# A change to a kernel

A Trainium2 kernel in raw Bass. Each change is traced through the code before it is run; then its result is given, and at the end why.

## The inputs

From the reference program:

~~~python
D_MODEL = 2048
BATCH = 1
SEQ = 256
DEPTH = 1
N_META = 16
GRID_W = 64
ROW_WIN = 8
COL_WIN = 16
NA_HEAD_DIM = 64
NA_WIDTH = D_MODEL // 2
NA_HEADS = NA_WIDTH // NA_HEAD_DIM
SSM_WIDTH = D_MODEL // 2
SSM_GROUP = 16
SSM_GROUPS = SSM_WIDTH // SSM_GROUP
SSM_STATE = 64
DT_MIN = 1e-3
DT_MAX = 1e-1
D_FF = ((8 * D_MODEL // 3 + 255) // 256) * 256
CONV_W = 3
RMS_EPS = 1e-6
IN_SPLITS = [NA_WIDTH, 2 * NA_WIDTH, 3 * NA_WIDTH, 3 * NA_WIDTH + SSM_WIDTH,
             3 * NA_WIDTH + SSM_WIDTH + D_MODEL]
IN_COLS = 3 * NA_WIDTH + SSM_WIDTH + 2 * D_MODEL
kernel_name = "hybrid_natten_s5_convffn_encoder"
_drawn_inputs = setup_inputs
def setup_inputs(seed: int = 0) -> dict:
    key = jax.random.key(seed)
    ks = jax.random.split(key, 24)
    f32 = jnp.float32
    G, N, C = SSM_GROUPS, SSM_STATE, SSM_GROUP
    def nrm(k, shape, scale):
        return jax.random.normal(k, shape, f32) * scale
    n_idx = jnp.arange(N, dtype=f32)
    lam_re = -0.5 + 0.01 * jax.random.normal(ks[5], (DEPTH, 2, G, N), f32)
    lam_im = math.pi * n_idx + 0.01 * jax.random.normal(ks[6], (DEPTH, 2, G, N), f32)
    log_step = jax.random.uniform(ks[7], (DEPTH, 2, G), f32, math.log(DT_MIN), math.log(DT_MAX))
    b_scale = (2.0 * C) ** -0.5
    c_scale = (2.0 * N) ** -0.5
    return {
        "x": nrm(ks[0], (BATCH, SEQ, D_MODEL), 1.0),
        "meta_tokens": nrm(ks[1], (N_META, D_MODEL), 1.0),
        "norm1_g": 1.0 + nrm(ks[2], (DEPTH, D_MODEL), 0.02),
        "w_in": nrm(ks[3], (DEPTH, D_MODEL, IN_COLS), D_MODEL ** -0.5),
        "na_rpb": nrm(ks[4], (DEPTH, NA_HEADS, 2 * ROW_WIN - 1, 2 * COL_WIN - 1), 0.02),
        "ssm_lam_re": lam_re,
        "ssm_lam_im": lam_im,
        "ssm_log_step": log_step,
        "ssm_b_re": nrm(ks[8], (DEPTH, 2, G, N, C), b_scale),
        "ssm_b_im": nrm(ks[9], (DEPTH, 2, G, N, C), b_scale),
        "ssm_c_re": nrm(ks[10], (DEPTH, 2, G, C, N), c_scale),
        "ssm_c_im": nrm(ks[11], (DEPTH, 2, G, C, N), c_scale),
        "ssm_d": nrm(ks[12], (DEPTH, SSM_WIDTH), 1.0),
        "w_glu": nrm(ks[13], (DEPTH, SSM_WIDTH, SSM_WIDTH), SSM_WIDTH ** -0.5),
        "w_proj_na": nrm(ks[14], (DEPTH, NA_WIDTH, D_MODEL), NA_WIDTH ** -0.5),
        "w_proj_ssm": nrm(ks[15], (DEPTH, SSM_WIDTH, D_MODEL), SSM_WIDTH ** -0.5),
        "w_out": nrm(ks[16], (DEPTH, D_MODEL, D_MODEL), D_MODEL ** -0.5),
        "norm2_g": 1.0 + nrm(ks[17], (DEPTH, D_MODEL), 0.02),
        "w_up": nrm(ks[18], (DEPTH, D_MODEL, 2 * D_FF), D_MODEL ** -0.5),
        "conv_w": nrm(ks[19], (DEPTH, CONV_W, D_FF), CONV_W ** -0.5),
        "conv_b": nrm(ks[20], (DEPTH, D_FF), 0.01),
        "w_down": nrm(ks[21], (DEPTH, D_FF, D_MODEL), D_FF ** -0.5),
        "final_g": 1.0 + nrm(ks[22], (D_MODEL,), 0.02),
    }
def setup_inputs(seed=0):
    import zlib
    import numpy as np
    out = dict(_drawn_inputs(seed))
    spreads = {}
    factors = {'norm1_g': 8.0,
     'na_rpb': 23.808,
     'ssm_lam_re': 64.0,
     'ssm_lam_im': 27.286,
     'ssm_log_step': 25.911,
     'ssm_b_re': 39.76,
     'ssm_b_im': 39.432,
     'ssm_c_re': 39.392,
     'ssm_c_im': 39.568,
     'norm2_g': 3.647,
     'conv_b': 23.946,
     'final_g': 7.971}
    for name, (base, spread) in spreads.items():
        noise = np.random.default_rng([zlib.crc32(name.encode()), seed]).standard_normal(out[name].shape)
        drawn = base * np.exp(spread * noise) if base else spread * noise
        out[name] = __import__('jax').numpy.asarray(drawn.astype(out[name].dtype))
    for name, factor in factors.items():
        out[name] = (out[name] * factor).astype(out[name].dtype)
    return out
~~~

## The kernel

This version passes the check below. Parts that the changes do not touch are left out, as marked.

~~~python
import math
from contextlib import ExitStack
import numpy as np
import concourse.bass as bass
from concourse import mybir
D_MODEL = 2048
SEQ = 256
N_META = 16
GRID_W = 64
ROW_WIN = 8
COL_WIN = 16
DH = 64
HEADS = (D_MODEL // 2) // DH
HALF = D_MODEL // 2
GROUP = 16
GROUPS = HALF // GROUP
STATE = 64
D_FF = ((8 * D_MODEL // 3 + 255) // 256) * 256
EPS = 1e-6
SEED = 4
DIRS = 2
P = 128
L = N_META + SEQ
LIVE = N_META - 2
NL = L - LIVE
KT = D_MODEL // P
KH = HALF // P
FT = D_FF // P
DEPTH = 4
UNIT = 1024
CB = 256
UKT = UNIT // CB
G_SCAN = 6
G_SSM = 2
G_ATT = 2 * KT // 2 - G_SCAN - G_SSM
# ... lines 36 to 41 stand in the diff
PPU = PAIRS // (4 * G_SSM)
GRID_ROWS = SEQ // GRID_W
# ... lines 44 to 55 left out
def encoder_block(nc, x, meta, norm1_g, w_in, rpb, lam_re, lam_im, log_step, b_re, b_im, c_re, c_im,
                  ssm_d, w_glu, w_proj_na, w_proj_ssm, w_out, norm2_g, w_up, conv_w, conv_b, w_down,
                  final_g, out):
    F = mybir.dt.float32
    R = mybir.dt.float32r
# ... lines 61 to 63 left out
    ds = bass.ds
# ... lines 65 to 71 left out
    with ctx:
        def sem(name):
            return ctx.enter_context(nc.semaphore(name))
        base = (nc.sbuf_base + 31) // 32 * 32
        cursor = [base]
        def keep(name, shape, dt=F):
            t = nc.alloc_sbuf_tensor_at(name, shape, dt, offset=cursor[0])
            cursor[0] += (int(np.prod(shape[1:])) * 4 + 31) // 32 * 32
            return t
# ... lines 81 to 83 left out
        hnh = keep("act_hi", [P, KT, L], R)
        hnl = keep("act_lo", [P, KT, L], R)
        o_tr = cursor[0]
        tr = keep("norm_ring", [P, DEPTH, L])
# ... lines 88 to 93 stand in the diff
        gains = keep("gains", [P, 2 * KT])
# ... lines 95 to 100 stand in the diff
            return nc.alloc_sbuf_tensor_at(name, shape, dt, offset=arena + off)
        xtok = at("x_tokens", 0, [P, 3, D_MODEL])
        X = at("scan_states", 0, [P, NCH + 1, 2 * DIRS, PAIRS])
        gate_ssm = at("gate_ssm", 0, [P, KT, NL])
        ygh = at("gelu_hi", 16512, [P, KH, NL], R)
        ygl = at("gelu_lo", 16512 + 8256, [P, KH, NL], R)
        o_y = 35328
        yT = at("y_ssm", o_y, [P, KH, L])
        x0T = at("x_feature_major", o_y, [P, KT, L])
        braw = at("b_raw", 24576, [P, 2, DIRS * PAIRS, GROUP])
        o_u = o_y + KH * L * 4
        U = at("u_chunks", o_u, [P, PAIRS, NCH])
        stg = at("qkv_stage", o_u + 8704, [P, 2, 2, L])
        vst = at("v_stage", o_u + 8704 + 4352, [P, 3, CB])
# ... lines 115 to 118 left out
        BB = at("b_bar", o_p, [P, DIRS * PAIRS, 3, GROUP])
        CC = at("c_slots", o_p + 12288, [P, DIRS * PAIRS, 3, GROUP])
# ... lines 121 to 123 left out
        o_r = o_p + 32256
        cnat = at("c_rows", o_r, [P, DIRS, KH, 2, STATE])
# ... lines 126 to 134 left out
        t1p = at("t1_p", o_r, [P, 320])
        t2p = at("t2_p", o_r + 1280, [P, 320])
# ... lines 137 to 150 stand in the diff
        vs = at("v_ring", o_a + 4256, [P, 2, 3, P])
        bi = at("bias_ring", o_a + 7328, [P, 4, EWIN, GRID_W])
        S = at("scores", o_a + 13472, [P, 2, 2, L])
# ... lines 154 to 169 left out
        xT = at("xT", o_x, [P, KT, L])
# ... lines 171 to 174 left out
        ps = ctx.enter_context(nc.psum_tensor("ps", [P, 8, 512], F))
        s_x = [sem(f"x_loaded_{h}") for h in range(2)]
        s_gain = sem("gains_loaded")
        s_gtp = sem("gains_transposed")
        s_gcp = sem("gains_copied")
        s_par = sem("params_loaded")
        s_fg = sem("final_gain_loaded")
        s_raw = [sem(f"unit_loaded_{i}") for i in range(DEPTH)]
        s_hi = sem("unit_hi_made")
        s_lo = sem("unit_split")
# ... lines 185 to 197 stand in the diff
        s_xre = sem("xT_reloaded")
        s_rows = sem("rows_ready")
        s_ptp = sem("params_transposed")
        s_pcp = sem("params_copied")
        s_pd = sem("param_step_dve")
# ... lines 203 to 205 left out
        s_u = sem("u_chunks_ready")
        s_kev = sem("qkv_block_copied")
        s_kst = sem("qk_stored")
        s_vtd = sem("v_block_copied")
        s_vtp = sem("v_transposed")
        s_vcp = sem("v_copied")
        s_vst = sem("v_stored")
        s_wd = sem("w_fwd_made")
        s_wp = sem("w_bwd_made")
        s_wtp = sem("w_transposed")
        s_wts = sem("w_copied")
        s_sps = sem("chunk_inputs_summed")
        s_ssb = sem("chunk_inputs_copied")
        s_scan = sem("scan_done")
        s_bz = sem("b_masked_zeroed")
        s_bb = sem("b_masked_filled")
        s_gd = sem("g_fwd_made")
        s_gp = sem("g_bwd_made")
        s_kps = sem("kernel_summed")
        s_tm = sem("toeplitz_copied")
        s_yps = sem("y_summed")
        s_ysb = sem("y_copied")
        s_ysa = sem("y_copied_by_act")
# ... lines 229 to 237 left out
        s_nm = sem("row_max_ready")
# ... lines 239 to 241 left out
        s_ptsb = sem("probs_copied")
        s_pv = sem("pv_summed")
        s_ah = sem("attn_hi_made")
        s_al = sem("attn_lo_made")
# ... lines 246 to 254 left out
        s_g = sem("gates_made")
# ... lines 256 to 260 left out
        s_mx = sem("mix_made")
        s_mh = sem("mix_hi_made")
        s_ml = sem("mix_lo_made")
        s_h1 = sem("h1_block_added")
# ... lines 265 to 267 left out
        s_ge = sem("hidden_gelu_made")
        s_fm = sem("hidden_made")
        s_fh = sem("hidden_hi_made")
        s_fl = sem("hidden_lo_made")
# ... lines 272 to 279 left out
        U_U, U_V, U_K, U_Q, U_G = 0, 16, 32, 48, 64
# ... lines 281 to 286 left out
        ITERS_IN = 2
# ... lines 288 to 352 left out
        def hi_unit(act, base_u, k):
            act.wait_ge(s_raw[k % DEPTH], base_u * 4 + 16 * (k // DEPTH + 1))
            if not (isinstance(base_u, int) and base_u + k < DEPTH):
                act.wait_ge(s_used, base_u + (k - DEPTH + 1))
            act.activation(slot(whi, k), slot(raw, k), ACT.Copy).then_inc(s_hi, 1)
        def lo_unit(pool, base_u, k):
            pool.wait_ge(s_hi, base_u + (k + 1))
            pool.tensor_tensor(slot(wlo, k), slot(raw, k), slot(whi, k).bitcast(F), ALU.subtract).then_inc(s_lo, 1)
        def split_loop(eng, unit, first, iters, per):
# ... lines 362 to 374 stand in the diff
            full = [P, 2, n, GROUP]
            a = t1[:, 0:4 * n * GROUP].rearrange("p (q r n c) -> p q r n c", q=2, r=2, c=GROUP)
# ... lines 377 to 387 left out
        def w_make(eng, pair, sl, d, t1, t2):
            return matrices(eng, Wn, pwW, BB, 1, 0, pair, sl, d, t1, t2)
        def g_make(eng, pair, sl, d, t1, t2):
            return matrices(eng, Gn, pwG, CC, 0, 1, pair, sl, d, t1, t2)
        def y_copy(copy, eng, p, i, k, half, done):
            eng.wait_ge(s_yps, p + (k + 1 + SEED))
            b = k % PB
            for j in range(half * CHUNK // 2, (half + 1) * CHUNK // 2):
                dst = yT[32 * b:32 * b + 32, ds(i + k // PB, 1), :].rearrange("p a (c j) -> p j (a c)", j=CHUNK)[:, j, :]
                last = copy(dst, ps[32 * j:32 * j + 32, 6 + k % 2, 0:NCH])
# ... lines 398 to 404 stand in the diff
            pool.memset(padt[:, :], 0.0)
            pool.drain()
            pool.affine_select(out=ident[:, :], in_=ident[:, :], compare_op=ALU.not_equal, fill=1.0,
                               base=0, pattern=[[-1, P]], channel_multiplier=1).then_inc(s_const, 1)
# ... lines 409 to 416 left out
            for r in range(QROWS):
                m = mask[r * GRID_W:(r + 1) * GRID_W, COL_WIN:GRID_W]
                pool.affine_select(out=m, in_=m, compare_op=ALU.is_ge, fill=MASKED,
# ... lines 420 to 429 stand in the diff
                           rpb[0, :, ROW_WIN - GRID_ROWS:ROW_WIN - GRID_ROWS + DROWS, :]).then_inc(s_pad2, 16)
            split_loop(pool, lo_unit, U_U, ITERS_IN, 8)
            split_loop(pool, lo_unit, U_V, ITERS_IN - 1, 8)
            def w_bwd(p, k):
# ... lines 434 to 444 stand in the diff
                lo_unit(pool, U_K - 8 + DEPTH, k)
            with pool.Fori(0, ITERS_IN - 1) as i:
# ... lines 447 to 485 left out
            split_loop(pool, lo_unit, U_PROJ, 4, 8)
            split_loop(pool, lo_unit, U_OUT, 4, 8)
            split_loop(pool, lo_unit, U_UP, FT // 4, 16)
# ... lines 489 to 525 stand in the diff
            act.dma_start(drow[:, :], ssm_d[0].rearrange("(q c) -> q c", q=PAIRS)).then_inc(s_par, 16)
            for n in range(3):
# ... lines 528 to 555 stand in the diff
            act.wait_ge(s_pcp, 2)
# ... lines 557 to 559 left out
            act.activation(v(9), v(7), ACT.Sin, scale=0.5).then_inc(s_pa, 1)
            for d in range(DIRS):
                for q in range(2):
                    n = 2 * d + q
                    act.wait_ge(s_ctp, n + 1)
                    for h in range(2):
                        hs = slice(64 * h, 64 * h + 64)
                        for sl, part, sign in ((0, 0, 1.0), (1, 1, -1.0), (2, 0, -1.0)):
                            src = ps[64 * part:64 * part + 64, 4 + n, :].rearrange("p (q g c) -> p q g c", g=2, c=GROUP)
                            last = act.activation(CC[hs, d * PAIRS + 16 * q:d * PAIRS + 16 * (q + 1), sl, :],
                                                  src[:, :, h, :], ACT.Copy, scale=sign)
                    last.then_inc(s_ccp, 1)
            def v_copy(i, k, start):
                act.wait_ge(s_vtp, 2 * i + (k + 1 + SEED))
# ... lines 574 to 583 stand in the diff
                              vst[:, 0:2, :]).then_inc(s_vst, 16)
                act.dma_start(v_d[2 * P:L, ds(col, CB)], vst[0:N_META, 2, :]).then_inc(s_vst, 16)
# ... lines 586 to 605 left out
            def wt_copy(p, k):
                act.wait_ge(s_wtp, p + (k + 1 + SEED))
                act.wait_ge(s_sps, p + (k - 1 + SEED))
                act.activation(WT[:, k % 2, :, :].rearrange("p a b -> p (a b)"), ps[:, 4 + k % 2, :], ACT.Copy)\
                   .then_inc(s_wts, 1)
            def k_blocks(i, start):
                for k in range(8):
                    wt_copy(16 * i, 2 * k)
# ... lines 614 to 620 stand in the diff
                        store_block(i, k // 4, L, 0, k_d, km, N_META)
            k_blocks(0, True)
            with act.Fori(1, ITERS_IN) as i:
                k_blocks(i, False)
            with act.Fori(0, ITERS_IN) as i:
# ... lines 626 to 644 stand in the diff
                    src = BB[hs, :, 1:3, :].rearrange("p (d q) r c -> p d q r c", d=DIRS)[:, :, ds(p + k, 1), :, :]
                    last = act.activation(Bm[hs, k % GSLOTS, :, :, GROUP * h:GROUP * (h + 1)],
                                          src.rearrange("p d q r c -> p d (q r) c"), ACT.Copy)
                last.then_inc(s_bb, 1)
            act.wait_ge(s_bz, 1)
# ... lines 650 to 662 left out
            def tm_block(i, last):
                for k in range(4):
                    for n in range(PPU * k, PPU * (k + 1), 2):
                        for pair in (n, n + 1):
                            tm_copy(4 * PPU * i, pair)
                            if not (last and pair >= 4 * PPU - GSLOTS):
                                b_copy(4 * PPU * i, pair + GSLOTS)
# ... lines 670 to 676 stand in the diff
            def att_load(b, j):
# ... lines 678 to 681 left out
                act.dma_start(vs[0:N_META, j, 2, :], v_d[2 * P:L, ds(b * P, P)]).then_inc(s_qkv[j], 16)
# ... lines 683 to 704 left out
            def att_iteration(i, start, last):
                for k in range(4):
# ... lines 707 to 710 left out
                    if k % 2 == 0 and (k or not start):
                        att_hi(i, k // 2 - 1)
# ... lines 713 to 720 stand in the diff
            act.wait_ge(s_vst, 16 * 8)
            act.wait_ge(s_ysb, PAIRS + SEED)
# ... lines 723 to 764 left out
            for i in range(4):
                for k in range(2):
                    for n in range(4):
                        hi_unit(act, (U_OUT + DEPTH) + 8 * i, 4 * k + n)
                    act.wait_ge(s_h1, 2 * i + (k + 1 + SEED))
                    for m in range(2):
                        tile = 4 * i + (2 * k + m)
                        act.activation(hnh[:, ds(tile, 1), 0:NL].rearrange("p k n -> p (k n)"),
                                       xT[:, ds(tile, 1), LIVE:L].rearrange("p k n -> p (k n)"), ACT.Copy,
# ... lines 774 to 780 stand in the diff
                for k in range(2):
# ... lines 782 to 805 left out
            for n in range(KT // 2):
                act.wait_ge(s_ot, n + 1)
                act.activation(sqt[:, n % 2, :], ps[:, n, :], ACT.Square, accum_out=fin[:, 0, n:n + 1]).then_inc(s_sum, 1)
                act.drain()
            act.wait_ge(s_var, 3)
            act.activation(fin[:, 1, 4:6], fin[:, 1, 2:4], ACT.Sqrt).then_inc(s_sd, 1)
            act.wait_ge(s_rs, 1)
# ... lines 813 to 840 stand in the diff
            dve.wait_ge(s_ptp, 1)
# ... lines 842 to 936 left out
            dve.nop().then_inc(s_pd, 1)
# ... lines 938 to 944 stand in the diff
                dst = X[:, 1:NCH + 1, :, ds(p + k, 1)].rearrange("p c r q -> p (r q) c")
                src = ps[:, 6 + k % 2, 0:4 * NCH].rearrange("p (r c) -> p r c", c=NCH)
                dve.tensor_copy(dst[:, 0:2, :], src[:, 0:2, :])
                dve.tensor_copy(dst[:, 2:4, :], src[:, 2:4, ::-1]).then_inc(s_ssb, 1)
            dve.wait_ge(s_bz, 1)
            w_fwd(0, 0)
            w_fwd(0, 2)
            def in_block(i, last):
                for k in range(0, 8, 2):
                    s_copy(8 * i, k)
                    s_copy(8 * i, k + 1)
                    if not (last and k >= 8 - WSLOTS):
# ... lines 957 to 966 stand in the diff
            parts = ps[:, 4, 2 * half:4 * half].rearrange("p (o d r q) -> p d o r q", o=2, d=DIRS, r=2)
            def scan_step(c):
                here = X[:, c, :, :].rearrange("p r q -> p (r q)").unsqueeze(1).to_broadcast([P, 2, half])
                after = X[:, c + 1, :, :].rearrange("p (d r) q -> p d r q", d=DIRS)
                dve.tensor_tensor(prod, here, step, ALU.mult)
                for r in range(2):
                    dve.drain()
                    dve.tensor_tensor(after, after, parts[:, :, :, r, :], ALU.add)
                dve.drain()
# ... lines 976 to 991 stand in the diff
            dve.tensor_scalar(smf, ps[0:2, 2:4, 0:P], SCALE, None, ALU.mult)
# ... lines 993 to 1004 left out
            def out_block(i, last):
                for k in range(0, 4 * PPU, 2):
                    for n in (k, k + 1):
                        y_copy(dve.tensor_copy, dve, 4 * PPU * i, 4 * PPU // PB * i, n, 0, s_ysb)
                    if not (last and k >= 4 * PPU - GSLOTS):
# ... lines 1010 to 1019 stand in the diff
                dve.wait_ge(s_ptps, 4 * i + (k - 1 + SEED))
# ... lines 1021 to 1044 left out
            def att_iteration(i, start):
                for k in range(4):
                    att_scores(i, k)
                    if start and k == 0:
                        dve.wait_ge(s_ysa, PAIRS + SEED)
                        dve.wait_ge(s_ygh, 1)
                        dve.tensor_tensor(ygl[:, :, :], yT[:, :, LIVE:L], ygh[:, :, :].bitcast(F), ALU.subtract).then_inc(s_ygl, 1)
# ... lines 1052 to 1057 stand in the diff
            att_lo(HEADS // 4 - 1, 1)
            dve.wait_ge(s_m8, 1)
            dve.tensor_tensor(anl[:, :, 0:2], ps[:, 3, 0:2 * KH].rearrange("p (b t) -> p b t", t=2),
                              anh[:, :, 0:2].bitcast(F), ALU.subtract).then_inc(s_mal, 1)
# ... lines 1062 to 1162 left out
        def _(pe):
# ... lines 1164 to 1166 left out
            def half_unit(base_u, k, q, units, m, xh, xl, lo, n, bank):
                if m == 0:
                    pe.wait_ge(s_lo, base_u + (k + 1))
                for t in range(UKT):
                    kt = q * UKT + t
                    cols = slice(t * CB + m * P, t * CB + (m + 1) * P)
                    o = ps[:, bank, 0:n]
                    low = xl[kt // KH][:, kt % KH, lo:lo + n] if isinstance(xl, tuple) else xl[:, kt, lo:lo + n]
                    mm(o, slot(whi, k)[:, cols], xh[:, kt, lo:lo + n], start=kt == 0, stop=False)
                    mm(o, slot(whi, k)[:, cols], low, start=False, stop=False)
                    ins = mm(o, slot(wlo, k)[:, cols], xh[:, kt, lo:lo + n], start=False, stop=kt == units * UKT - 1)
                if m == 1:
                    ins.then_inc(s_used, 1)
            def product(base_u, k0, units, xh, xl, lo, n, banks, split_before=None, split=s_nl):
                for q in range(units):
                    if split_before is not None:
# ... lines 1183 to 1213 stand in the diff
            for n in range(2):
                nc.tensor.transpose(ps[:, 7, 48 + 88 * n:48 + 88 * (n + 1)], crow[:, n, :], ident[0:88, 0:88])
# ... lines 1216 to 1407 left out
            with pe.Fori(0, 4) as i:
                for k in range(2):
                    pe.wait_ge(s_mx, 4 * i + (2 * k - 2 + SEED))
                    product(U_PROJ + 8 * i, 4 * k, 2, anh, anl, 0, NL, (4 * k, 4 * k + 1))
                    pe.wait_ge(s_zl, KH)
                    product(U_PROJ + 8 * i, 4 * k + 2, 2, zh, zl, 0, NL, (4 * k + 2, 4 * k + 3))
            def out_blocks(i, start):
                for k in range(2):
                    pe.wait_ge(s_h1, 2 * i + (k - 1 + SEED))
# ... lines 1417 to 1428 stand in the diff
                    pe.wait_ge(s_fm, 4 * i + (2 * k - 2 + SEED))
                    product(U_UP + 16 * i, 8 * k, 4, hnh, hnl, 0, NL, (4 * k, 4 * k + 1), KT + SEED)
                    product(U_UP + 16 * i, 8 * k + 4, 4, hnh, hnl, 2, SEQ, (4 * k + 2, 4 * k + 3))
            def down(base_u, kt, k, first, final):
                pe.wait_ge(s_lo, base_u + (k + 1))
# ... lines 1434 to 1462 left out
def kernel(**inputs):
# ... lines 1464 to 1469 left out
    for name in _INS:
        a = _np.ascontiguousarray(inputs[name])
        arrays[f"in_{name}"] = a
        args.append(nc.dram_tensor(f"in_{name}", a.shape, _mybir.dt.from_np(a.dtype), kind="ExternalInput").ap())
    args.append(nc.dram_tensor("out_h", (1, SEQ, D_MODEL), _mybir.dt.float32, kind="ExternalOutput").ap())
# ... lines 1475 to 1477 left out
~~~

## The check

Each version is built for the chip and then run in the instruction-level simulator with its race detector on. The run must end, and the outputs must be finite and agree with the reference within bounds. A version can fail by a data race, a semaphore race, a deadlock, NaN or inf, wrong values, a read of memory that it has not written, or a refusal by the build. The simulator fills memory that was never written with NaN and refuses most reads of bytes that still belong to an earlier tile. The race detector takes semaphore waits and drains, with what follows from them, as order. Queue order serves between TensorE's matmuls and transposes, except in the row-tile case below; on another engine it does not order a compute instruction's write after an earlier compute instruction's read, whatever the distance. It also counts as data races, when nothing orders them, two engines on one PSUM bank and 32-partition quadrant, reads included; two matmuls from different row tiles of one tiling mode into one bank and quadrant; and two Pool instructions in which different Q7 cores both read or both write the same 16 partitions, the cores being counted from each operand's start partition. A wait on an engine's compute instruction covers its earlier compute instructions. Most reads of SBUF or PSUM bytes last written under another tensor's name are refused, padding included.

## Change 1, to the kernel above

~~~diff
--- before.py
+++ after.py
@@ -36,6 +36,7 @@
 CHUNK = 4
 NCH = L // CHUNK
 PAIRS = GROUPS // 2
+SCAN_STEPS = 9
 WSLOTS = 4
 GSLOTS = 4
 PB = P // (2 * GROUP)
@@ -88,6 +89,8 @@
         vm = nc.alloc_sbuf_tensor_at("v_meta", [N_META, KH, P], F, offset=o_tr)
         o_sq = cursor[0]
         sq = keep("square_ring", [P, 2, L])
+        dg = nc.alloc_sbuf_tensor_at("scale_diagonals", [P, 3, P], F, offset=o_sq)
+        sqj = nc.alloc_sbuf_tensor_at("token_squares_out", [P, HALF], F, offset=o_tr)
         rstd = keep("rstd", [P, L])
         ident = keep("ident", [P, P])
         ones = keep("ones", [P, P])
@@ -95,6 +98,7 @@
         cvw = keep("conv_params", [P, 4 * FT])
         mask = keep("col_mask", [P, GRID_W])
         stat = keep("att_stats", [P, 4, 2, 2])
+        tst = keep("token_stats", [P, 3, 4])
         arena = (cursor[0] + 31) // 32 * 32
         def at(name, off, shape, dt=F):
             assert off % 32 == 0 and arena + off + int(np.prod(shape[1:])) * 4 <= nc.sbuf_usable_end, (name, off)
@@ -137,14 +141,15 @@
         Tm = at("toeplitz", o_r + 2560, [P, 2, P])
         Bm = at("b_masked", o_r + 3584, [P, GSLOTS, DIRS, 2, 2 * GROUP])
         o_g = o_r + 6656
-        Wn = at("w_nat", o_g, [P, WSLOTS, DIRS, 2, P])
+        Wn = at("w_nat", o_y, [P, WSLOTS, DIRS, 2, P])
         WT = at("w_tr", o_g + 8192, [P, 2, 2 * DIRS, P])
         pwW = at("pow_in", o_r + 21088, [P, DIRS * PAIRS, 2, CHUNK])
         gate_na = at("gate_na", o_g, [P, KT, NL])
         t1v = nc.alloc_sbuf_tensor_at("t1_v", [P, 320], F, offset=o_sq)
-        t2v = nc.alloc_sbuf_tensor_at("t2_v", [P, 320], F, offset=o_sq + 1280)
-        qm = nc.alloc_sbuf_tensor_at("q_meta", [P, KH, 2], F, offset=o_sq + 2560)
-        km = nc.alloc_sbuf_tensor_at("k_meta", [P, KH, N_META], F, offset=o_sq + 2624)
+        t2w = at("t2_w", o_g, [P, 256])
+        t2v = at("t2_v", o_r + 21088, [P, 320])
+        qm = nc.alloc_sbuf_tensor_at("q_meta", [P, KH, 2], F, offset=o_sq + 1280)
+        km = nc.alloc_sbuf_tensor_at("k_meta", [P, KH, N_META], F, offset=o_sq + 1344)
         o_a = o_p
         qs = at("q_ring", o_a, [P, 2, NL])
         ks = at("k_ring", o_a + 2080, [P, 2, L])
@@ -185,13 +190,16 @@
         s_used = sem("unit_consumed")
         s_const = sem("constants_made")
         s_xtp = sem("x_transposed")
+        s_tsq = sem("token_squares_made")
+        s_dg = sem("scale_diagonals_made")
+        s_rb = sem("scale_spread")
+        s_sc = sem("block_scaled")
         s_xt = sem("xT_copied")
         s_sq = sem("squares_made")
         s_ss = sem("squares_summed")
         s_sq_used = sem("square_tile_summed")
         s_var = sem("variance_made")
         s_sd = sem("deviation_made")
-        s_nt = sem("norm_tile_made")
         s_nh = sem("norm_hi_made")
         s_nl = sem("norm_lo_made")
         s_spill = sem("xT_spilled")
@@ -362,13 +370,6 @@
             with eng.Fori(0, iters) as i:
                 for k in range(per):
                     unit(eng, (first + DEPTH) + per * i, k)
-        def norm_lo(pool, which, n):
-            with pool.Fori(0, KT // DEPTH) as i:
-                for k in range(DEPTH):
-                    pool.wait_ge(s_nh, DEPTH * i + (KT * which + k + 1))
-                    pool.tensor_tensor(hnl[:, ds(DEPTH * i + k, 1), 0:n].rearrange("p k n -> p (k n)"), tr[:, k, 0:n],
-                                       hnh[:, ds(DEPTH * i + k, 1), 0:n].rearrange("p k n -> p (k n)").bitcast(F),
-                                       ALU.subtract).then_inc(s_nl, 1)
         def matrices(eng, dst, powers, tab, first, second, pair, sl, d, t1, t2):
             n = powers.shape[3]
             dq = ds(pair + d * PAIRS, 2)
@@ -398,7 +399,7 @@
             last.then_inc(done, 1)
         @block.gpsimd
         def _(pool):
-            pool.sem_inc(s_nl, SEED)
+            pool.memset(tst[:, :, :], 1.0)
             pool.memset(ones[:, :], 1.0).then_inc(s_const, 1)
             pool.memset(ident[:, :], 0.0)
             pool.memset(mask[:, :], 0.0)
@@ -420,10 +421,8 @@
                                    base=COL_WIN // 2 - 1 - COL_WIN, pattern=[[-1, far]], channel_multiplier=1)
                 pool.drain()
             pool.drain()
-            for k in range(DEPTH - 1):
+            for k in range(DEPTH):
                 lo_unit(pool, 0, k)
-            norm_lo(pool, 0, L)
-            lo_unit(pool, 0, DEPTH - 1)
             pool.dma_start(pad_d, padt[:, 0:PADW]).then_inc(s_pad1, 16)
             pool.wait_ge(s_pad1, 16)
             pool.dma_start(pad_d[:, GRID_W - COL_WIN:GRID_W - COL_WIN + RPB_COLS].rearrange("(h d) c -> h d c", h=HEADS),
@@ -434,11 +433,12 @@
                 pool.wait_ge(s_wtp, p + (k - WSLOTS + 2 + SEED))
                 w_make(pool, p + k, k % WSLOTS, 1, t1p, t2p).then_inc(s_wp, 2)
                 pool.drain()
-            pool.wait_ge(s_pd, 1)
+            pool.wait_ge(s_spill, 16)
+            pool.memset(Wn[:, :, :, :, :], 0.0)
             pool.wait_ge(s_ccp, 4)
-            pool.memset(Wn[:, :, :, :, :], 0.0)
             pool.memset(Bm[:, :, :, :, :], 0.0).then_inc(s_bz, 1)
             pool.drain()
+            pool.wait_ge(s_pd, 1)
             for k in range(8):
                 if k in (3, 5):
                     w_bwd(0, k - 3)
@@ -489,37 +489,10 @@
             split_loop(pool, lo_unit, U_DOWN, FT // 2 - 1, 4)
         @block.scalar
         def _(act):
-            for seeded in (s_ptsb, s_g, s_ge, s_u, s_kev, s_vtd, s_vcp, s_wts, s_tm, s_ysa):
+            for seeded in (s_ptsb, s_ge, s_kev, s_vtd, s_vcp, s_wts, s_tm, s_ysa):
                 act.sem_inc(seeded, SEED)
             for n, g in enumerate((norm1_g[0], norm2_g[0])):
                 act.dma_start(grow[n * KT:(n + 1) * KT, :], g.rearrange("(k p) -> k p", p=P)).then_inc(s_gain, 16)
-            def squares(src, tile, t, ring, k, lo, n):
-                act.wait_ge(s_sq_used, t + (SEED - ring.shape[1]))
-                act.activation(ring[:, k, 0:n], src[:, ds(tile, 1), lo:lo + n].rearrange("p k n -> p (k n)"),
-                               ACT.Square).then_inc(s_sq, 1)
-            def norm_root(which, n):
-                act.wait_ge(s_var, which + 1)
-                act.activation(rstd[:, 0:n], rstd[:, 0:n], ACT.Sqrt).then_inc(s_sd, 1)
-            def norm_hi(which, n):
-                with act.Fori(0, KT // DEPTH) as i:
-                    for k in range(DEPTH):
-                        act.wait_ge(s_nt, DEPTH * i + (KT * which + k + 1))
-                        act.activation(hnh[:, ds(DEPTH * i + k, 1), 0:n].rearrange("p k n -> p (k n)"),
-                                       tr[:, k, 0:n], ACT.Copy).then_inc(s_nh, 1)
-            def root_table():
-                act.drain()
-                act.activation(stat[:, 0, 0, 0:1], ones[:, 0:1], ACT.Sqrt)
-            act.wait_ge(s_const, 1)
-            root_table()
-            with act.Fori(0, KT // DEPTH) as i:
-                for k in range(DEPTH):
-                    act.wait_ge(s_xt, DEPTH * i + (k + 1))
-                    squares(x0T, DEPTH * i + k, DEPTH * i + (k + 1), tr, k, 0, L)
-            for k in range(DEPTH - 1):
-                hi_unit(act, 0, k)
-            norm_root(0, L)
-            norm_hi(0, L)
-            hi_unit(act, 0, DEPTH - 1)
             act.dma_start(rows[:, 0, :], lam_re[0].rearrange("d (q g) n -> (d q) (g n)", g=2)).then_inc(s_par, 16)
             act.dma_start(rows[:, 1, :], lam_im[0].rearrange("d (q g) n -> (d q) (g n)", g=2)).then_inc(s_par, 16)
             act.dma_start(lst[:, 0:2], log_step[0].rearrange("d (q g) -> (d q) g", g=2)).then_inc(s_par, 16)
@@ -528,28 +501,47 @@
                 act.dma_start(crow[n % 2 * FT:(n % 2 + 1) * FT, n // 2, :],
                               conv_w[0, n].rearrange("(k p) -> k p", p=P)).then_inc(s_par, 16)
             act.dma_start(crow[FT:2 * FT, 1, :], conv_b[0].rearrange("(k p) -> k p", p=P)).then_inc(s_par, 16)
+            def squares(src, tile, t, ring, k, lo, n):
+                act.wait_ge(s_sq_used, t + (SEED - ring.shape[1]))
+                act.activation(ring[:, k, 0:n], src[:, ds(tile, 1), lo:lo + n].rearrange("p k n -> p (k n)"),
+                               ACT.Square).then_inc(s_sq, 1)
+            def norm_root(which, n):
+                act.wait_ge(s_var, which + 1)
+                act.activation(rstd[:, 0:n], rstd[:, 0:n], ACT.Sqrt).then_inc(s_sd, 1)
+            def root_table():
+                act.drain()
+                act.activation(stat[:, 0, 0, 0:1], ones[:, 0:1], ACT.Sqrt)
+            act.wait_ge(s_const, 1)
+            root_table()
+            act.wait_ge(s_gcp, 1)
+            for k in range(KT):
+                act.wait_ge(s_xt, k + 1)
+                act.activation(hnh[:, k, :], x0T[:, k, :], ACT.Copy, scale=gains[:, k:k + 1]).then_inc(s_nh, 1)
+                if k % 4 == 1:
+                    hi_unit(act, 0, k // 4)
+            act.wait_ge(s_const, 2)
+            for t, n in ((0, P), (1, P), (2, N_META)):
+                for h in range(2):
+                    act.wait_ge(s_x[h], 64)
+                    act.activation(sqj[0:n, :], xtok[0:n, t, h * HALF:(h + 1) * HALF], ACT.Square,
+                                   accum_out=tst[0:n, t, h:h + 1]).then_inc(s_tsq, 1)
+                    act.wait_ge(s_tsq, 2 * t + h + 1)
+            act.wait_ge(s_var, 1)
+            act.activation(tst[:, :, 2], tst[:, :, 2], ACT.Sqrt).then_inc(s_sd, 1)
+            loads = []
             for r, b in enumerate((b_re, b_im)):
                 for d in range(DIRS):
-                    act.dma_start(braw[:, r, d * PAIRS:(d + 1) * PAIRS, :],
-                                  b[0, d].rearrange("(q g) n c -> (g n) q c", g=2)).then_inc(s_par, 16)
+                    loads.append((braw[:, r, d * PAIRS:(d + 1) * PAIRS, :], b[0, d].rearrange("(q g) n c -> (g n) q c", g=2)))
             for r, c in enumerate((c_re, c_im)):
                 for d in range(DIRS):
-                    act.dma_start(cnat[:, d, :, r, :],
-                                  c[0, d].rearrange("(k g) c n -> (g c) k n", k=KH)).then_inc(s_par, 16)
-            act.wait_ge(s_spill, 16)
-            with act.Fori(0, ITERS_IN) as i:
-                for k in range(2):
-                    for n in range(4):
-                        hi_unit(act, (U_U + DEPTH) + 8 * i, 4 * k + n)
-                    act.wait_ge(s_used, 8 * i + (U_U + 4 * (k + 1)))
-                    for m in range(2):
-                        for b in range(PB):
-                            for j in range(CHUNK):
-                                src = ps[32 * b:32 * b + 32, 2 * k + m, 0:L].rearrange("p (c j) -> p j c", j=CHUNK)
-                                pair = i * (4 * PB) + ((2 * k + m) * PB + b)
-                                last = act.activation(U[32 * j:32 * j + 32, ds(pair, 1), :].rearrange("p a c -> p (a c)"),
-                                                      src[:, j, :], ACT.Copy)
-                    last.then_inc(s_u, 1)
+                    loads.append((cnat[:, d, :, r, :], c[0, d].rearrange("(k g) c n -> (g c) k n", k=KH)))
+            for k in range(8):
+                hi_unit(act, U_U + DEPTH, k)
+                dst, src = loads[k]
+                act.dma_start(dst, src).then_inc(s_par, 16)
+            with act.Fori(1, ITERS_IN) as i:
+                for k in range(8):
+                    hi_unit(act, (U_U + DEPTH) + 8 * i, k)
             v = lambda n: prm[:, n, :]
             act.wait_ge(s_pcp, 1)
             act.activation(v(3), v(2), ACT.Exp).then_inc(s_pa, 1)
@@ -574,10 +566,11 @@
                 if not start:
                     act.wait_ge(s_vst, 64 * i + 32 * k)
                 b = 4 + 2 * (k % 2)
-                act.activation(vst[:, 0:2, :], ps[:, b, :].rearrange("p (a b) -> p a b", a=2), ACT.Copy)
-                act.activation(vst[0:N_META, 2, :], ps[0:N_META, b + 1, 0:CB], ACT.Copy)
+                for t in range(2):
+                    act.activation(vst[:, t, :], ps[:, b, t * CB:(t + 1) * CB], ACT.Copy, scale=tst[:, t, 3:4])
+                act.activation(vst[0:N_META, 2, :], ps[0:N_META, b + 1, 0:CB], ACT.Copy, scale=tst[0:N_META, 2, 3:4])
                 act.activation(vm[:, ds(4 * i + 2 * k, 2), :].rearrange("p a b -> p (a b)"),
-                               ps[0:N_META, b, 0:CB], ACT.Copy).then_inc(s_vcp, 1)
+                               ps[0:N_META, b, 0:CB], ACT.Copy, scale=tst[0:N_META, 0, 3:4]).then_inc(s_vcp, 1)
                 act.wait_ge(s_vcp, 2 * i + (k + 1 + SEED))
                 col = i * (2 * CB) + k * CB
                 act.dma_start(v_d[0:2 * P, ds(col, CB)].rearrange("(k p) c -> p k c", p=P),
@@ -614,7 +607,7 @@
                     wt_copy(16 * i, 2 * k + 1)
                     hi_unit(act, (U_K + DEPTH) + 8 * i, k)
                     if k % 4 == 3:
-                        act.wait_ge(s_used, 8 * i + (U_K + k + 1))
+                        act.wait_ge(s_sc, 2 * i + (k // 4 + 1))
                         act.wait_ge(s_vtp, 4 + SEED)
                         if not start:
                             act.wait_ge(s_kst, 64 * i)
@@ -626,19 +619,10 @@
                 for k in range(2):
                     for n in range(4):
                         hi_unit(act, (U_Q + DEPTH) + 8 * i, 4 * k + n)
-                    act.wait_ge(s_used, 8 * i + (U_Q + 4 * (k + 1)))
+                    act.wait_ge(s_sc, 2 * i + (4 + k + 1))
                     act.wait_ge(s_kst, 64 * i + 128)
                     store_block(i, k, NL, 4, q_d, qm, 2)
-            def gate_block(gate, f, base_u, used, banks):
-                act.wait_ge(s_used, base_u + used)
-                act.activation(gate[:, ds(f, 2), :], ps[:, banks:banks + 2, 0:NL], ACT.Copy).then_inc(s_g, 1)
-            with act.Fori(0, G_SCAN // 2) as i:
-                for k in range(2):
-                    for n in range(4):
-                        hi_unit(act, (U_G + DEPTH) + 8 * i, 4 * k + n)
-                    if k == 0:
-                        act.wait_ge(s_ssb, PAIRS + SEED)
-                    gate_block(gate_na, 4 * i + 2 * k, 8 * i, U_G + 4 * (k + 1), 2 * k)
+            split_loop(act, hi_unit, U_G, G_SCAN // 2, 8)
             def b_copy(p, k):
                 for h in range(2):
                     hs = slice(64 * h, 64 * h + 64)
@@ -670,7 +654,6 @@
                         for pair in (n, n + 1):
                             y_copy(act_copy, act, 4 * PPU * i, 4 * PPU // PB * i, pair, 1, s_ysa)
                     hi_unit(act, (U_G + DEPTH + 4 * G_SCAN) + 4 * i, k)
-                gate_block(gate_na, 2 * i + 2 * G_SCAN, 4 * i, U_G + 4 * G_SCAN + 4, 0)
             with act.Fori(0, G_SSM - 1) as i:
                 tm_block(i, False)
             tm_block(G_SSM - 1, True)
@@ -713,8 +696,6 @@
                         if not (last and k):
                             att_load(2 * i + (k // 2 + 1), (k // 2 + 1) % 2)
                     hi_unit(act, (att_u + DEPTH) + 8 * i, 2 * k + 1)
-                    if k % 2 == 1:
-                        gate_block(gate_ssm, 4 * i + (k - 1), 8 * i, att_u + 2 * (k + 1), 6)
                     att_pt(i, k)
             act.wait_ge(s_pad3, 16 * GRID_W)
             act.wait_ge(s_kst, 16 * 16)
@@ -774,7 +755,7 @@
                                        scale=gains[:, ds(tile + KT, 1)]).then_inc(s_nh, 1)
                     for m in range(2):
                         tile = 4 * i + (2 * k + m)
-                        squares(xT, tile, tile + (KT + 1), sq, m, LIVE, NL)
+                        squares(xT, tile, tile + 1, sq, m, LIVE, NL)
             root_table()
             norm_root(1, NL)
             with act.Fori(0, FT // 4) as i:
@@ -813,28 +794,59 @@
             act.activation(otok[:, 1, :], otok[:, 1, :], ACT.Copy, scale=fin[:, 1, 7:8]).then_inc(s_oc1, 1)
         @block.vector
         def _(dve):
-            for seeded in (s_nm, s_al, s_mx, s_h1, s_fm, s_fl, s_ssb, s_ysb):
+            for seeded in (s_nl, s_u, s_g, s_nm, s_al, s_mx, s_h1, s_fm, s_fl, s_ssb, s_ysb):
                 dve.sem_inc(seeded, SEED)
+            dve.wait_ge(s_gtp, 1)
+            dve.tensor_copy(gains[:, :], ps[:, 7, 0:2 * KT]).then_inc(s_gcp, 1)
+            dve.wait_ge(s_gcp, 1)
+            def x_lo(k):
+                dve.wait_ge(s_nh, k + 1)
+                dve.scalar_tensor_tensor(out=hnl[:, k, :], in0=ps[:, 4 + k % 3, 0:L], scalar=gains[:, k:k + 1],
+                                         in1=hnh[:, k, :].bitcast(F), op0=ALU.mult, op1=ALU.subtract).then_inc(s_nl, 1)
             for k in range(KT):
                 dve.wait_ge(s_xtp, k + 1)
-                dve.tensor_copy(x0T[:, k, :], ps[:, k % 4, 0:L]).then_inc(s_xt, 1)
+                dve.tensor_copy(x0T[:, k, :], ps[:, 4 + k % 3, 0:L]).then_inc(s_xt, 1)
+                if k:
+                    x_lo(k - 1)
+            x_lo(KT - 1)
+            dve.wait_ge(s_tsq, 6)
+            dve.tensor_tensor(tst[:, :, 2], tst[:, :, 0], tst[:, :, 1], ALU.add)
+            dve.drain()
+            dve.tensor_scalar(tst[:, :, 2], tst[:, :, 2], 1.0 / D_MODEL, EPS, ALU.mult, ALU.add).then_inc(s_var, 1)
+            dve.wait_ge(s_sd, 1)
+            dve.reciprocal(tst[:, :, 3], tst[:, :, 2])
+            dve.drain()
+            for t in range(3):
+                last = dve.tensor_scalar(dg[:, t, :], ident[:, :], tst[:, t, 3:4], None, ALU.mult)
+            last.then_inc(s_dg, 1)
+            dve.wait_ge(s_rb, 1)
+            dve.tensor_copy(rstd[:, :], ps[:, 6, 0:L])
+            dve.drain()
+            def scale_block(banks, lo, done):
+                n = L - lo
+                two = ps[:, banks:banks + 2, 0:n]
+                dve.tensor_tensor(two, two, rstd[:, lo:L].unsqueeze(1).to_broadcast([P, 2, n]), ALU.mult).then_inc(done, 1)
+            def gate_block(gate, f, banks):
+                two = gate[:, f:f + 2, :] if isinstance(f, int) else gate[:, ds(f, 2), :]
+                dve.tensor_tensor(two, ps[:, banks:banks + 2, 0:NL],
+                                  rstd[:, LIVE:L].unsqueeze(1).to_broadcast([P, 2, NL]), ALU.mult).then_inc(s_g, 1)
+            dve.wait_ge(s_spill, 16)
+            for n in range(2 * ITERS_IN):
+                dve.wait_ge(s_used, U_U + 4 * (n + 1))
+                for m in range(2):
+                    for b in range(PB):
+                        rows32 = slice(32 * b, 32 * b + 32)
+                        for j in range(CHUNK):
+                            src = ps[rows32, 2 * (n % 2) + m, 0:L].rearrange("p (c j) -> p j c", j=CHUNK)
+                            last = dve.tensor_tensor(U[32 * j:32 * j + 32, (2 * n + m) * PB + b, :], src[:, j, :],
+                                                     rstd[rows32, :].rearrange("p (c j) -> p j c", j=CHUNK)[:, j, :], ALU.mult)
+                last.then_inc(s_u, 1)
             def norm(which, n):
-                dve.wait_ge(s_ss, which + 1)
+                dve.wait_ge(s_ss, which)
                 dve.tensor_scalar(rstd[:, 0:n], ps[:, 6, 0:n], 1.0 / D_MODEL, EPS, ALU.mult, ALU.add).then_inc(s_var, 1)
-                if which == 0:
-                    dve.wait_ge(s_gtp, 1)
-                    dve.tensor_copy(gains[:, :], ps[:, 7, 0:2 * KT]).then_inc(s_gcp, 1)
                 dve.wait_ge(s_sd, which + 1)
                 dve.reciprocal(rstd[:, 0:n], rstd[:, 0:n])
                 dve.drain()
-            norm(0, L)
-            with dve.Fori(0, KT // DEPTH) as i:
-                for k in range(DEPTH):
-                    dve.wait_ge(s_nl, DEPTH * i + SEED)
-                    dve.scalar_tensor_tensor(
-                        out=tr[:, k, :], in0=x0T[:, ds(DEPTH * i + k, 1), :].rearrange("p k n -> p (k n)"),
-                        scalar=gains[:, ds(DEPTH * i + k, 1)], in1=rstd[:, :],
-                        op0=ALU.mult, op1=ALU.mult).then_inc(s_nt, 1)
             dve.wait_ge(s_par, 16 * 16)
             dve.tensor_copy(rows[:, 2, :].rearrange("p (g n) -> p g n", g=2),
                             lst[:, 0:2].unsqueeze(2).to_broadcast([DIRS * PAIRS, 2, STATE])).then_inc(s_rows, 1)
@@ -938,7 +950,7 @@
             dve.memset(X[:, 0, :, :], 0.0)
             def w_fwd(p, k):
                 dve.wait_ge(s_wtp, p + (k - WSLOTS + 2 + SEED))
-                w_make(dve, p + k, k % WSLOTS, 0, t1v, t2v).then_inc(s_wd, 2)
+                w_make(dve, p + k, k % WSLOTS, 0, t1v, t2w).then_inc(s_wd, 2)
                 dve.drain()
             def s_copy(p, k):
                 dve.wait_ge(s_sps, p + (k + 1 + SEED))
@@ -957,10 +969,15 @@
                         w_fwd(8 * i, k + WSLOTS)
                     lo_unit(dve, (U_K + DEPTH) + 4 * i, k // 2)
             dve.wait_ge(s_lo, U_K + DEPTH)
-            with dve.Fori(0, PAIRS // 8 - 1) as i:
-                in_block(i, False)
-            in_block(PAIRS // 8 - 1, True)
-            dve.drain()
+            for i in range(PAIRS // 8):
+                in_block(i, i == PAIRS // 8 - 1)
+                dve.wait_ge(s_used, U_K + 4 * (i + 1))
+                scale_block(2 * (i % 2), 0, s_sc)
+            dve.drain()
+            def g_fwd(p, k):
+                dve.wait_ge(s_yps, p + (k - GSLOTS + 2 + SEED))
+                g_make(dve, p + k, k % GSLOTS, 0, t1v, t2v).then_inc(s_gd, 2)
+                dve.drain()
             half = DIRS * 2 * PAIRS
             step = ps[:, 4, 0:2 * half].rearrange("p (o n) -> p o n", o=2)
             prod = ps[:, 4, 2 * half:4 * half].rearrange("p (o n) -> p o n", o=2)
@@ -976,16 +993,21 @@
             dve.wait_ge(s_wts, PAIRS + SEED)
             dve.tensor_copy(step, A2[:, :, :, :, :].rearrange("p o d r q -> p o (d r q)"))
             dve.drain()
-            for c in range(NCH - 1):
-                scan_step(c)
-            dve.nop().then_inc(s_scan, 1)
-            def g_fwd(p, k):
-                dve.wait_ge(s_yps, p + (k - GSLOTS + 2 + SEED))
-                g_make(dve, p + k, k % GSLOTS, 0, t1v, t2v).then_inc(s_gd, 2)
-                dve.drain()
-            dve.wait_ge(s_bz, 2)
-            for k in range(0, GSLOTS, 2):
-                g_fwd(0, k)
+            for n in range(4 + G_SCAN):
+                for c in range(min(SCAN_STEPS * n, NCH - 1), min(SCAN_STEPS * (n + 1), NCH - 1)):
+                    scan_step(c)
+                if SCAN_STEPS * n < NCH - 1 <= SCAN_STEPS * (n + 1):
+                    dve.nop().then_inc(s_scan, 1)
+                if n == 4 + G_SCAN - 1:
+                    dve.wait_ge(s_bz, 2)
+                    for k in range(0, GSLOTS, 2):
+                        g_fwd(0, k)
+                if n < 4:
+                    dve.wait_ge(s_used, U_Q + 4 * (n + 1))
+                    scale_block(2 * (n % 2), LIVE, s_sc)
+                else:
+                    dve.wait_ge(s_used, U_G + 4 * (n - 3))
+                    gate_block(gate_na, 2 * (n - 4), 2 * (n % 2))
             dve.wait_ge(s_m1, 1)
             smf = sm[:, :, :, :].rearrange("p a b c -> p a (b c)")
             sm3 = sm[:, :, :, :].rearrange("p a b c -> p (a b) c")
@@ -1010,10 +1032,11 @@
                         g_fwd(4 * PPU * i, k + GSLOTS)
                     if k % PPU == PPU - 2:
                         lo_unit(dve, (U_G + DEPTH + 4 * G_SCAN) + 4 * i, k // PPU)
+                dve.wait_ge(s_used, U_G + 4 * G_SCAN + 4 * (i + 1))
+                gate_block(gate_na, 2 * i + 2 * G_SCAN, 0)
             dve.wait_ge(s_lo, U_G + DEPTH + 4 * G_SCAN)
-            with dve.Fori(0, G_SSM - 1) as i:
-                out_block(i, False)
-            out_block(G_SSM - 1, True)
+            for i in range(G_SSM):
+                out_block(i, i == G_SSM - 1)
             def att_scores(i, k):
                 dve.wait_ge(s_qk, 4 * i + (k + 1))
                 dve.wait_ge(s_bm, 4 * i + (k + 1))
@@ -1052,6 +1075,9 @@
                     att_norm(i, k)
                     if k % 2 == 0 and (k or not start):
                         att_lo(i, k // 2 - 1)
+                    if k % 2 == 1:
+                        dve.wait_ge(s_used, 8 * i + (U_G + 4 * (G_SCAN + G_SSM) + 2 * (k + 1)))
+                        gate_block(gate_ssm, 4 * i + (k - 1), 6)
             att_iteration(0, True)
             with dve.Fori(1, G_ATT // 2) as i:
                 att_iteration(i, False)
@@ -1183,31 +1209,43 @@
                         pe.wait_ge(split, split_before + UKT * (q + 1))
                     for m in range(2):
                         half_unit(base_u, k0 + q, q, units, m, xh, xl, lo, n, banks[m])
-            pe.wait_ge(s_const, 2)
-            for k in range(KT):
-                if k % KH == 0:
-                    pe.wait_ge(s_x[k // KH], 64)
-                if k >= 4:
-                    pe.wait_ge(s_xt, k - 3)
-                cs = slice(k * P, (k + 1) * P)
-                nc.tensor.transpose(ps[:, k % 4, 0:P], xtok[:, 0, cs], ident[:, :])
-                nc.tensor.transpose(ps[:, k % 4, P:2 * P], xtok[:, 1, cs], ident[:, :])
-                nc.tensor.transpose(ps[:, k % 4, 2 * P:L], xtok[0:N_META, 2, cs], ident[0:N_META, 0:N_META]).then_inc(s_xtp, 1)
             def norm_sum(t, first, last, ring, k, n):
                 pe.wait_ge(s_sq, t)
                 mm(ps[:, 6, 0:n], ones[:, :], ring[:, k, 0:n], start=first, stop=last).then_inc(s_sq_used, 1)
             def norm_summed(which):
-                pe.wait_ge(s_sq_used, KT * (which + 1) + SEED)
+                pe.wait_ge(s_sq_used, KT * which + SEED)
                 pe.nop().then_inc(s_ss, 1)
-            for k in range(KT):
-                norm_sum(k + 1, k == 0, k == KT - 1, tr, k % DEPTH, L)
-            norm_summed(0)
+            pe.wait_ge(s_const, 2)
             pe.wait_ge(s_gain, 32)
             nc.tensor.transpose(ps[:, 7, 0:2 * KT], grow[:, :], ident[0:2 * KT, 0:2 * KT]).then_inc(s_gtp, 1)
-            with pe.Fori(0, ITERS_IN) as i:
+            def x_transposes(k):
+                if k % KH == 0:
+                    pe.wait_ge(s_x[k // KH], 64)
+                if k >= 3:
+                    pe.wait_ge(s_nl, k - 2 + SEED)
+                cs = slice(k * P, (k + 1) * P)
+                b = 4 + k % 3
+                nc.tensor.transpose(ps[:, b, 0:P], xtok[:, 0, cs], ident[:, :])
+                nc.tensor.transpose(ps[:, b, P:2 * P], xtok[:, 1, cs], ident[:, :])
+                nc.tensor.transpose(ps[:, b, 2 * P:L], xtok[0:N_META, 2, cs], ident[0:N_META, 0:N_META]).then_inc(s_xtp, 1)
+            for k in range(4):
+                x_transposes(k)
+            for q in range(4):
+                for m in range(2):
+                    if q < 3:
+                        x_transposes(4 * q + 4 + 2 * m)
+                        x_transposes(4 * q + 5 + 2 * m)
+                    pe.wait_ge(s_nl, UKT * (q + 1) + SEED)
+                    half_unit(U_U, q, q, 4, m, hnh, hnl, 0, L, m)
+            pe.wait_ge(s_dg, 1)
+            for t, n in ((0, P), (1, P), (2, N_META)):
+                ins = mm(ps[:, 6, t * P:t * P + n], ones[0:n, :], dg[0:n, t, 0:n], start=True, stop=True)
+            ins.then_inc(s_rb, 1)
+            product(U_U, 4, 4, hnh, hnl, 0, L, (2, 3))
+            with pe.Fori(1, ITERS_IN) as i:
                 for k in range(2):
                     pe.wait_ge(s_u, 2 * i + (k - 1 + SEED))
-                    product(U_U + 8 * i, 4 * k, 4, hnh, hnl, 0, L, (2 * k, 2 * k + 1), SEED)
+                    product(U_U + 8 * i, 4 * k, 4, hnh, hnl, 0, L, (2 * k, 2 * k + 1))
             pe.wait_ge(s_par, 16 * 16)
             pe.wait_ge(s_rows, 1)
             pe.wait_ge(s_gcp, 1)
@@ -1417,12 +1455,12 @@
                     product(U_OUT + 8 * i, 4 * k, 4, mxh, mxl, 0, NL, (2 * k, 2 * k + 1), 0, s_ml)
                     for m in range(2):
                         if k or not start:
-                            norm_sum(4 * i + (KT + 2 * k + m - 1), start and m == 0, False, sq, m, NL)
+                            norm_sum(4 * i + (2 * k + m - 1), start and m == 0, False, sq, m, NL)
             out_blocks(0, True)
             with pe.Fori(1, 4) as i:
                 out_blocks(i, False)
             for m in range(2):
-                norm_sum(2 * KT + m - 1, False, m == 1, sq, m, NL)
+                norm_sum(KT + m - 1, False, m == 1, sq, m, NL)
             norm_summed(1)
             with pe.Fori(0, FT // 4) as i:
                 for k in range(2):
~~~

### Trace

Step 1. The hunks, in order.
- Constants: `SCAN_STEPS = 9`.
- `dg` at `o_sq`, `sqj` at `o_tr`, new `tst`.
- `Wn` moves from `o_g` to `o_y`; `t2w` at `o_g`; `t2v` moves to `o_r + 21088`; `qm`, `km` shift down by 1280.
- Semaphores `s_tsq`, `s_dg`, `s_rb`, `s_sc` come, `s_nt` goes.
- Pool: `norm_lo` and the `s_nl` seed go, `tst` memset comes, the `Wn` memset waits on `s_spill`.
- ACT: hi parts of gained x, token squares, eight loads between units, v copies scaled by `tst`; u copies and gates leave.
- DVE: gains copy, `x_lo`, diagonals, `rstd` from bank 6, u, k, q and gate blocks multiplied by `rstd`; scan cut into slices; `g_fwd` with `t2v`.
- PE: transposes through banks 4 to 6 mixed with the first product in banks 0 and 1; diagonal matmuls in bank 6; norm counts lowered by KT.

Step 2. PE start-up. `x_transposes(k)` uses bank 4 + k % 3 and, from k = 3, waits for `s_nl` at k + 2, which is `x_lo(k - 3)` of the same bank after a seed of 4. At k = 3, `x_lo(0)` frees bank 4. A middle one, k = 9, waits for 11, given by `x_lo(6)`. Bank 4 + 15 % 3 = 4 for the last waits for 17, given by `x_lo(12)`. ACT's read is of `x0T`, so `x_lo` is the last reader of a bank.
Can the interleaving jam? `half_unit` for q = 0 needs `s_nl` = 8, so `x_lo(3)`, and transposes 0 to 5 have been issued. Its weights need `hi_unit(act, 0, 0)`, issued after k = 1. At q = 3 all sixteen transposes are issued and `hi_unit` 3 follows k = 13. No cycle there.

Step 3. Token statistics. Who fills `tst[16:, 2, :]`? `pool.memset(tst[:, :, :], 1.0)` precedes the counted `ones` memset, and ACT waits for `s_const` 2. DVE follows through `s_tsq` 6. `sqj` takes 4096 of the 4352 bytes at `o_tr`; each write waits for the previous `s_tsq`. `vm` later overlays those bytes from ACT and is written before use.

Step 4. Scale spread. `dg` takes 1536 bytes at `o_sq`, over `t1v` (0 to 1280), `qm` (1280 to 1344) and the start of `km` (1344 to 1856), inside the 2176 of `sq`. DVE's later `t1v` writes follow `dve.wait_ge(s_rb, 1)`, so PE has read `dg`. ACT's `qm` and `km` stores follow `s_sc`, which follows that wait. In bank 6, each matmul has start and stop set, so clearing bits cannot lose a finished third: the Trainium skill's PSUM page says the start clears bits, not data. `x_lo` of every bank-6 tile is behind `s_nl` 20, waited for at q = 3.

Step 5. `Wn` on `x0T`. Pool waits for `s_spill`. Is ACT's read of `x0T` finished? The pool's U units wait for `s_hi` from instructions behind those activations, which covers them. DVE's `U` writes over the upper half of `x0T` wait for `s_spill` and have `s_nh` 16. `Wn` takes 8192 bytes of the 8704 in `yT`; the first `yT` write comes after `s_wts` 36 on DVE, and that count needs every transpose of `Wn`. ACT has itself made those copies. `w_fwd` follows `s_bz` 1, after the memset.

Step 6. Counts. `norm(1)` waits for `s_ss` 1 and raises `s_var` and `s_sd` to 2, matching `norm_root(1)`, with the final wait at 3. `squares` now starts at 1 + 4 - 2 = 3, below the seed of 4, as two ring slots need. `s_par` still gains eight from the new `loads`. `s_sc` reaches 4 for k and 8 for q, and ACT asks for 1 to 4, then 5 to 8.

Step 7. Scan slices. NCH = 68, so 67 steps: n = 0 does 0 to 8, n = 7 does 63 to 66, where 63 < 67 <= 72 raises `s_scan`; n = 8 and 9 do none. q and gate blocks touch banks 0 to 3, the scan bank 4. The multiplications have one PSUM input plus `rstd` from SBUF, legal for DVE. Gates n = 4 to 9 write tiles 0 to 11 of `gate_na`.

Step 8. Does `gate_na` meet anything live? It starts at `o_g` = `o_r + 6656`. One tile is 258 * 4 = 1032 bytes, sixteen are 16512. Tiles 0 to 11 end at 12384, over `t2w` (0 to 1024) and `WT` (8192 to 12288), both dead after `s_wts` 36 and the last `s_ssb` copies.
`t2v` is at `o_r + 21088`, which is `o_g + 14432`, and is 1280 bytes: 14432 to 15712. Tile 13 spans 13416 to 14448. Tiles 14 and 15 span 14448 to 16512. So `t2v` lies on the last 16 bytes of tile 13 and on most of the last two tiles.

Step 9. Is `t2v` dead when tile 13 is written? The first overlay, `pwW`, is: all w matrices are made before the scan. For `t2v` the order in `out_block` decides. PPU = 32 / 8 = 4, so a block has k = 0, 2, ..., 14.
- `out_block(0, False)`: `g_fwd(0, k + 4)` runs for all eight k, then `gate_block(gate_na, 2 * i + 2 * G_SCAN, 0)` with i = 0 writes tiles 12 and 13, bytes 12384 to 14448.
- `out_block(1, True)`: the condition skips only k >= 12, so `g_fwd(16, k + 4)` runs for k = 0 to 10. `g_make(dve, p + k, k % GSLOTS, 0, t1v, t2v)` uses `t2v` as scratch from its start. Its lines 377 to 387 are left out; the printed first temporary takes `t1[:, 0:4 * n * GROUP]` from column 0, and a second of that shape covers the first four floats for any n.
- Then tiles 14 and 15 are written, after the last `g_fwd`.
Could the old placement have hidden this? `t2v` was at `o_sq + 1280`, outside the arena; the overlap is new.

Step 10. What remains afterwards: columns 254 to 257 of tile 13 carry `t2v` data, last written under that name. Nothing printed rewrites tile 13. The reader of `gate_na` for the mix is left out, but the gate has 258 live tokens and the last four, columns 254 to 257, enter the output. Such a read is of bytes belonging to `t2v`, and it is refused. DVE writes both; a drain ends each `g_fwd` before the gate write, and the next block's `g_fwd` waits for `s_yps`, which PE raises there only after its wait for `s_g` from that gate block, so this is not first seen as a race.

Step 11. Remaining places. v scaling: `vm` takes rows 0 to 15 of token block 0 with `tst[0:N_META, 0, 3:4]`, matching its tokens. ACT reads `tst` column 3 after DVE's reciprocal, in the v stage behind DVE's parameter steps. `gate_ssm` in `att_iteration` waits for `s_used` at the old value, in bank pair 6. No further fault shows.

Step 12. Weighing. The overlap of `t2v` with tile 13 of `gate_na` is certain on every schedule, since one engine does both writes in program order. No earlier fault was found. The forecast is a refused read when the mix takes tile 13 of `gate_na`, its last four tokens belonging to `t2v`.

Verdict before the run: it reads memory that it has not written, or goes out of bounds (chance of passing: 6 in 100).

### Result

The version read memory that it had not written, or went out of bounds.

~~~text
RuntimeError: Attempt to read data for sbuf tensor gate_na_103 (id: 60) accessed memory that's potentially conflicting with
  - t2_v_106 (line 105, 
~~~

## Trying a fix

Steps 8 to 10 found it: `gate_na_103` is `gate_na`, `t2_v_106` is `t2v`; the message is cut after line 105. The repair tried here keeps `t2v` off tile 13, which ends at `o_r + 21104`. Offset 21120 puts it wholly in tiles 14 and 15.

~~~diff
--- before.py
+++ after.py
@@ -148,5 +148,5 @@
         t1v = nc.alloc_sbuf_tensor_at("t1_v", [P, 320], F, offset=o_sq)
         t2w = at("t2_w", o_g, [P, 256])
-        t2v = at("t2_v", o_r + 21088, [P, 320])
+        t2v = at("t2_v", o_r + 21120, [P, 320])
         qm = nc.alloc_sbuf_tensor_at("q_meta", [P, KH, 2], F, offset=o_sq + 1280)
         km = nc.alloc_sbuf_tensor_at("k_meta", [P, KH, N_META], F, offset=o_sq + 1344)
~~~

`t2v` now spans bytes 14464 to 15744 of `gate_na`, and tiles 14 and 15 cover 14448 to 16512. Their write by `gate_block` follows the last `g_fwd` and its drain, and replaces every byte. `t2v` still lies inside the dead `pwW`, and no count changes. The risk is a second fault that the refused read hid, in late attention, in the mix or in a left-out overlay; a pass is the likelier outcome. Chance of passing: 83 in 100.

The patched version passed the check.

The pass confirms the cause and shows no second fault behind the refused read; the patched version was not run on a chip. The patch cures the fault: no `g_fwd` scratch falls on tile 13 any more, and tiles 14 and 15 are written after the last `g_fwd`. It adds no wait and gives up no part of the change. The printed code shows no other place to mend.

## Why change 1 failed

The deciding rule is the check's own: most reads of bytes last written under another tensor's name are refused, this one among them. Before the change `t2v` sat at `o_sq + 1280`, outside the arena, so no `g_fwd` could touch a tile of `gate_na` through it, whatever the order of the gate blocks.

By the code's addresses and order a chip would also hold scratch values in four gate columns per partition (not run).

The trace in hindsight. The forecast before the run was right in the kind of failure and in the pair of tensors. Step 8 found the overlap by byte count, and step 9 decided it by the order of the gate blocks and the `g_fwd` calls. Step 9 leaned on left-out lines 377 to 387 for `t2v` being written from its first column; step 10 leaned on an unseen reader of `gate_na`. The message confirms the pair and the read, though not that the reader is the mix. The patched version leaves the rest of the change as it was, so its pass settles the doubts closed in steps 2 to 7 and step 11 for the simulator.

To carry over. When scratch is moved into the space of a buffer that is filled in pieces, compute each piece's byte range and compare the time of its write with the last scratch use; an overlap of 16 bytes at a piece's end is enough when the scratch is written there between the piece's write and its read.
